# A change to a kernel

A Trainium2 kernel in raw Bass. Each change is traced through the code before it is run; then its result is given, and at the end why.

## The inputs

From the reference program:

~~~python
D_MODEL = 1024
BATCH = 1
SEQ = 256
DEPTH = 2
MEM_LEN = 256
DA_HEADS = 8
DA_HEAD_DIM = 64
DA_V_DIM = 2 * DA_HEAD_DIM
DA_WIDTH = DA_HEADS * DA_V_DIM
QK_WIDTH = DA_HEADS * 2 * DA_HEAD_DIM
LAMBDA_INIT_SCALE = 0.1
CONV_WIDTH = 512
CONV_K = 3
MEM_HEADS = 4
MEM_HEAD_DIM = 128
MEM_WIDTH = MEM_HEADS * MEM_HEAD_DIM
N_BRANCH = 3
ROPE_THETA = 10000.0
Q_BLOCK = 128
N_EXPERTS = 16
N_GROUPS = 4
EXPERTS_PER_GROUP = N_EXPERTS // N_GROUPS
TOP_K = 2
D_FF_EXPERT = 512
EXPERT_BLOCK = 128
LN_EPS = 1e-5
RMS_EPS = 1e-5
DEEPNORM_ALPHA = (2 * DEPTH) ** 0.25
DEEPNORM_BETA = (8 * DEPTH) ** -0.25
IN_SIZES = (QK_WIDTH, QK_WIDTH, DA_WIDTH, CONV_WIDTH, CONV_WIDTH, CONV_WIDTH, MEM_WIDTH, N_BRANCH * D_MODEL)
IN_COLS = sum(IN_SIZES)
IN_SPLITS = tuple(sum(IN_SIZES[:i + 1]) for i in range(len(IN_SIZES) - 1))
CTX_LEN = 256
GRID_W = 64
HEAD_DIM = 64
A_Q_HEADS = 6
A_KV_HEADS = 2
F_GROUPS = 4
F_GROUP_CH = 64
C_Q_HEADS = 6
C_KV_HEADS = 2
WINDOW = 128
NORM_EPS = 1e-6
def setup_inputs(seed=0):
    out = dict(first_inputs(seed))
    for name, value in second_inputs(seed + 1).items():
        if name != "x":
            out[name + "_2"] = value
    return out
def setup_inputs(seed=0):
    import zlib
    import numpy as np
    out = dict(_drawn_inputs(seed))
    spreads = {}
    factors = {'mem': 3.428,
     'lambda_q1': 8.0,
     'lambda_k1': 2.909,
     'lambda_q2': 6.58,
     'lambda_k2': 6.841,
     'diff_subln_g': 8.0,
     'w_mem_kv': 3.347,
     'w_br_mem': 3.481,
     'router_bias': 8.0,
     'b_ada_2': 3.621,
     'g_mix_2': 4.895,
     'q_norm_2': 8.0,
     'k_norm_2': 8.0,
     'sink_2': 8.0}
    for name, (base, spread) in spreads.items():
        noise = np.random.default_rng([zlib.crc32(name.encode()), seed]).standard_normal(out[name].shape)
        drawn = base * np.exp(spread * noise) if base else spread * noise
        out[name] = __import__('jax').numpy.asarray(drawn.astype(out[name].dtype))
    for name, factor in factors.items():
        out[name] = (out[name] * factor).astype(out[name].dtype)
    return out
~~~

## The kernel

This version passes the check below. Parts that the changes do not touch are left out, as marked.

~~~python
from contextlib import ExitStack, contextmanager
import math
import concourse.bass as bass
from concourse import mybir
ALU = mybir.AluOpType
ACT = mybir.ActivationFunctionType
F32 = mybir.dt.float32
I32 = mybir.dt.int32
AX_X = mybir.AxisListType.X
P = 128
D = 1024
DC = D // P
T = 256
TC = T // P
DEPTH = 2
HEADS = 8
MEM_HEADS = 4
# ... lines 18 to 24 stand in the diff
PER_GROUP = 4
# ... lines 26 to 29 left out
FK2 = FC2 // 2
# ... lines 31 to 36 stand in the diff
DOWN_BLOCKS = ((0, 3), (6, 4), (14, 4))
SLOTS = 64
PAIRS = EXPERTS // 2
RING = 6
TILE = 4096
HALF = T * D // P // 2
NEG = -1e30
ADA_TILES = 6 * D // 512
ADA_ROWS = 2 * ADA_TILES
ADA_LEAD = ADA_ROWS - 2
ADA_STEPS = (0, 1, 3, 5, 7, 9, 11, 13, 15, 17, 20, 21)
ALPHA = float((2 * DEPTH) ** 0.25)
LN_EPS = 1e-5
RMS_EPS = 1e-5
# ... lines 51 to 57 left out
OVER_INC = {"full_act": PAIRS // 2 + 6 * PAIRS, "read_act": PAIRS // 2 + 5 * PAIRS,
# ... lines 59 to 75 left out
    def next(self, name, n=1):
        self.k[name] = self.k.get(name, 0) + n
        return self.value(name)
# ... lines 79 to 82 left out
        before = dict(self.k)
# ... lines 84 to 93 left out
def build(nc, a, out):
    ctx = ExitStack()
    with ctx:
        def sb(name, shape, dt=F32):
            return ctx.enter_context(nc.sbuf_tensor(name, shape, dt))
# ... lines 99 to 108 left out
        s_full = {"act": sem("psum_full_for_act"), "dve": sem("psum_full_for_dve")}
        s_read = {"act": sem("psum_read_by_act"), "dve": sem("psum_read_by_dve")}
# ... lines 111 to 126 left out
        s_norm_v = sem("norm_out_by_vector")
        s_xtok = sem("token_rows_ready")
        s_square = sem("squares_ready")
# ... lines 130 to 132 left out
        s_norm = sem("norm_out_ready")
# ... lines 134 to 137 left out
        s_select = sem("selection_ready")
        s_rounds = sem("rounds_ready")
        s_sig = sem("sigmoid_ready")
        s_gate_read = sem("gate_product_read")
# ... lines 142 to 149 left out
        o_used = sem("overflow_weights_used")
# ... lines 151 to 160 left out
        s_keys = sem("memory_key_rows_ready")
# ... lines 162 to 175 left out
        ring = sb("ring", [P, RING, TILE])
        X = sb("X", [P, DC, 2 * T])
        memT = sb("memT", [P, DC, T])
        AR = sb("arena", [P, 18432])
# ... lines 180 to 186 stand in the diff
        behind = sb("behind", [P, P])
        cosT = sb("cosT", [P, T])
# ... lines 189 to 193 left out
        cond = sb("cond", [P, DC, ADA_LEAD + 32])
# ... lines 195 to 200 left out
        ln_eps = sb("ln_eps", [P, 1])
# ... lines 202 to 207 left out
        subg = sb("subg", [P, DEPTH])
        qk_norm = sb("qk_norm", [P, 2, DEPTH])
# ... lines 210 to 216 stand in the diff
            n = 1
            for s in shape:
                n *= s
            v = AR[:, start:start + n]
            if len(shape) == 2:
                v = v.rearrange("p (a b) -> p a b", a=shape[0])
            elif len(shape) == 3:
                v = v.rearrange("p (a b c) -> p a b c", a=shape[0], b=shape[1])
            return v
# ... lines 226 to 230 left out
        ang = view(14656, 6, T)
# ... lines 232 to 246 stand in the diff
        probT1 = [view(10248 + 512 * i, 4, P) for i in range(2)]
# ... lines 248 to 253 left out
        acc = view(8192, TC, D)
# ... lines 255 to 312 left out
        bank = [banks[:, i, :] for i in range(8)]
        block = ctx.enter_context(nc.Block())
        def lncol(which, l, c, n=1):
            return vecA[:, ds(16 * which + 8 * l + c, n)]
        def row_parts(ap):
            return ap.rearrange("p (q t) -> p q t", t=T)
        def settle(eng):
            eng.sem_inc(s_settled, 1)
        @block.sync
        def _(sp):
            C = Counts("sp")
            sp.dma_start(raw["x"], a["x"].rearrange("(c p) d -> p c d", p=P)).then_inc(s_x, 16)
            sp.sem_inc(s_free, RING)
            at = [0]
            held_by = {s: s - RING for s in range(RING)}
            def block_of(name, row):
                return a[name][ds(row, 1)].rearrange("a p n -> (a p) n")
            def tile(src, slot=None, start=0):
                s = at[0] % RING if slot is None else slot
                sp.wait_ge(s_free, RING + held_by[s] + 1)
                held_by[s] = at[0]
# ... lines 334 to 339 stand in the diff
                            sp.dma_start(raw[n], a[n].rearrange("(c p) d -> p c d", p=P)).then_inc(s_inputs, 16)
# ... lines 341 to 348 stand in the diff
                for c in (14, 15):
                    tile(block_of("w_in", l * 16 + c))
# ... lines 351 to 369 left out
                more = sp.value_load(rounds_i[0:1, 0:1])
                with sp.If(more >= 1):
                    sp.wait_ge(s_free, at[0] + RING)
                    settle(sp)
                    with sp.Fori(1, T // SLOTS) as rd:
                        with sp.Fori(0, PAIRS) as pr:
                            base = (l * (T // SLOTS - 1) + rd - 1) * PAIRS + pr
                            for i, name in enumerate(("w_exp_gate", "w_exp_up", "w_exp_down")):
                                for e in range(2):
                                    src = block_of(name, l * EXPERTS + pr * 2 + e)
                                    dst = ring[:, 2 * i + e, :]
# ... lines 381 to 447 left out
        N_OVER = T // SLOTS - 1
        def tokens2(l):
            return 2 * T if l < DEPTH - 1 else T
        Q_AT, K_AT, V_AT, F_AT = (0, 5), (3, 4), (8, 9), (10, 11)
# ... lines 452 to 471 left out
        def _(pe):
# ... lines 473 to 477 left out
            def mm(out, weights, moving, start, stop, more=False):
                ins = nc.tensor.matmul(out, weights, moving, start=start, stop=stop)
                if unsent[0] and (more or not stop):
                    ins.then_inc(s_free, unsent[0])
                    unsent[0] = 0
                return ins
# ... lines 484 to 487 left out
            def free(b):
                if b in last:
                    pe.wait_ge(*last.pop(b))
# ... lines 491 to 495 left out
            def all_read():
                release()
                wait_read("act")
                wait_read("dve")
                settle(pe)
                last.clear()
            def ring_bank(who):
                b = (0 if who == "act" else 2) + turn[who] % 2
                turn[who] += 1
                free(b)
                return b
# ... lines 507 to 593 left out
            def transposes(srcs, b, who):
                free(b)
                for i, s_ in enumerate(srcs):
                    ins = nc.tensor.transpose(bank[b][:, i * P:i * P + P], s_, ident[:])
                full(ins, b, who)
            def norm_sums(chunks, nt, mat, b, each=None):
                free(b)
                for c, ch in enumerate(chunks):
                    if each:
                        pe.wait_ge(each, C.next("square"))
                    ins = mm(bank[b][:, 0:nt], mat[:], ch, start=(c == 0), stop=(c == len(chunks) - 1))
                full(ins, b, "dve")
# ... lines 606 to 611 left out
            def square_step(squares, c, nt, b):
                pe.wait_ge(s_square, C.next("square"))
                sum_step(squares[:, c, 0:nt], c, nt, b)
            NORM_ORDER = (4, 0, 5, 1, 6, 2, 7, 3)
            def norm_chunk(k):
                if k < DC // 2:
# ... lines 618 to 637 stand in the diff
            def selections():
                pe.wait_ge(s_select, C.next("select"))
# ... lines 640 to 658 left out
            def rows_turned(row, banks_):
                by_vector, by_act = banks_
# ... lines 661 to 720 left out
            def expert_pairs():
# ... lines 722 to 732 left out
                def scatter(pr):
                    pe.wait_ge(*yex_copied[pr])
                    for i in range(2 * TC):
# ... lines 736 to 739 left out
                        for c0 in range(0, 512, width):
                            ins = mm(bank[b][:, c0:c0 + width], selT[:, pr, tc * P:tc * P + P],
                                     yex[:, nh * 512 + c0:nh * 512 + c0 + width], start=True, stop=True,
                                     more=(c0 + width < 512))
                        full(ins, b, "dve")
                def turned_selections():
                    for p2 in range(0, PAIRS, 2):
                        b = (7, 4)[(p2 // 2) % 2]
                        free(b)
                        for q in range(2):
                            for tc in range(TC):
                                ins = nc.tensor.transpose(bank[b][:, q * T + tc * P:q * T + tc * P + P],
                                                          selg2[:, tc, (p2 + q) * P:(p2 + q) * P + P], ident[:])
                        full(ins, b, "act")
# ... lines 754 to 759 stand in the diff
                        for k in range(DC):
                            if b == 0 and k % 4 == 0:
                                pe.wait_ge(*xg_copied[pr][k // 4])
# ... lines 763 to 793 left out
                    yex_copied.append(last[6])
# ... lines 795 to 802 stand in the diff
                    in2.append(slot(next_tile(), DC, 512))
                b = CTX_BANKS[n // 2]
                if n % 2 == 0:
                    free(b)
                for k in range(DC):
                    ins = mm(bank[b][:, (n % 2) * T:(n % 2) * T + T], in2[n // 4][:, k, (n % 4) * P:(n % 4) * P + P],
                             hctx[:, k, :], start=(k == 0), stop=(k == DC - 1))
                if n % 2:
                    full(ins, b, "act")
# ... lines 812 to 830 left out
            nc.tensor.transpose(bank[b][:, 128:224], stackB[0:96, :], ident[0:96, 0:96])
            full(nc.tensor.transpose(bank[b][:, 256:302], stackC[0:46, :], ident[0:46, 0:46]), b, "dve")
# ... lines 833 to 840 stand in the diff
                    tile_features(X, T, "dve")
# ... lines 842 to 848 stand in the diff
                tile_features(X, T, "dve")
# ... lines 850 to 862 stand in the diff
                def partial_sums(t):
                    w = slot(next_tile(), DC, 512)
                    if t == 0:
                        free(0)
                    at_row = ADA_LEAD - 2 * t
                    for k in range(DC):
                        g = k % 4
                        ins = mm(bank[0][32 * g:32 * g + 32, :], cond[:, k, at_row:at_row + 32], w[:, k, :],
                                 start=(t == 0 and k < 4), stop=(t == ADA_TILES - 1 and k >= 4))
                    if t == ADA_TILES - 1:
                        full(ins, 0, "act")
                    used()
# ... lines 875 to 881 left out
                exped, copied, summed = {}, {}, None
                for s in range(len(UNITS1) + 3):
                    if s < len(UNITS1):
# ... lines 885 to 889 left out
                        else:
# ... lines 891 to 897 stand in the diff
                                ins = mm(bank[b + c][:, 0:n * P], qT[r, h, n * P - P:n * P], kT[r, h, 0:n * P],
                                         start=True, stop=True, more=(c == 0))
                        ins.then_inc(s_scores, 1)
                        exped[s] = C.next("exp")
# ... lines 902 to 907 stand in the diff
                        free(6)
# ... lines 909 to 913 left out
                    if 0 <= s - 3 < len(UNITS1):
# ... lines 915 to 917 left out
                        for blk in range(TC if what == "mem" else 1):
                            for k in range(n):
                                values = vmem if what == "mem" else vtok
# ... lines 921 to 934 stand in the diff
                release()
# ... lines 936 to 984 left out
                full(mm(bank[5][:, 16:32], before[:], onehot[0][:, 1, :], start=False, stop=True), 5, "dve")
                free(6)
# ... lines 987 to 1022 stand in the diff
                square_step(h2, c, T, 4)
# ... lines 1024 to 1026 left out
            def row_unit(weights, tokens, sums, kh, lo_ready=None, hi_ready=None, sums_ready=None, each_used=None,
# ... lines 1028 to 1030 left out
                x_, c_ = tokens[:, :, 0:T], tokens[:, :, T:2 * T]
# ... lines 1032 to 1348 left out
        def _(act):
# ... lines 1350 to 1373 left out
            def take():
                act.wait_ge(s_full["act"], C.next("full_act"))
                b = turn[0] % 2
                turn[0] += 1
                return bank[b]
            def done(ins):
                ins.then_inc(s_read["act"], 1)
            def copy_chunk(dst, n=T, func=ACT.Copy, scale=1.0):
                done(fn(dst, take()[:, 0:n], func, scale=scale))
            def squares(chunks):
                for dst, src in chunks:
                    fn(dst, src, ACT.Square).then_inc(s_square, 1)
            def root(dst):
                act.wait_ge(s_var, C.next("var"))
                fn(dst, dst, ACT.Sqrt).then_inc(s_sqrt, 1)
# ... lines 1389 to 1391 left out
            def row_norm(src, t0, t1):
                act.wait_ge(s_var, C.next("var"))
                fn(rstd[:, t0:t1].unsqueeze(2), moments[:, t0:t1, 1:2], ACT.Sqrt, bias=ln_eps[:]).then_inc(s_sqrt, 1)
                act.wait_ge(s_moments, C.next("moments"))
# ... lines 1396 to 1405 stand in the diff
                    for c in range(DC):
                        fn(dst(i)[:, c, :], ident[:], ACT.Copy, scale=gate(c, i))
                    act.drain().then_inc(s_late_diag, 1)
            def first_product():
                act.wait_ge(s_full["act"], C.next("full_act"))
                n = C.next("unit", 6)
                if n > 6:
                    act.wait_ge(s_unit_read, n - 10)
                nc.scalar.copy(unit_first, bank[0][:]).then_inc(s_first, 1)
            def branch_gates():
                n = C.value("unit") - 6
                for nth, tc, half in ((1, 0, 0), (4, 0, 1), (5, 1, 1), (6, 1, 0)):
                    act.wait_ge(s_unit_read, n + nth)
                    g = gates[:, tc, 512 * half:512 * half + 512]
                    fn(g, g, ACT.Sigmoid).then_inc(s_branch_gate, 1)
# ... lines 1421 to 1436 left out
            def expert_pairs():
                def gathered():
                    for hb, b in ((0, 3), (1, 2)):
                        act.wait_ge(s_full["act"], C.next("full_act"))
                        done(nc.scalar.copy(xg[:, 4 * hb:4 * hb + 4, :], bank[b][:].rearrange("p (c s) -> p c s", c=4)))
                gathered()
                for pr in range(PAIRS):
                    act.wait_ge(s_full["act"], C.next("full_act"))
                    fn(sig1, bank[0][:], ACT.Sigmoid).then_inc(s_sig, 1)
                    if pr == 0:
                        for p2 in range(0, PAIRS, 2):
                            act.wait_ge(s_full["act"], C.next("full_act"))
                            done(nc.scalar.copy(selT[:, p2:p2 + 2, :].rearrange("p a t -> p (a t)"),
                                                bank[(7, 4)[(p2 // 2) % 2]][:]))
                    act.wait_ge(s_full["act"], C.next("full_act"))
                    done(nc.scalar.copy(hidT.rearrange("p a b -> p (a b)"), bank[2][:]))
                    if pr < PAIRS - 1:
                        gathered()
                    for nh in range(2):
                        act.wait_ge(s_full["act"], C.next("full_act"))
                        done(nc.scalar.copy(yex[:, 512 * nh:512 * nh + 512], bank[5 + nh][:]))
# ... lines 1458 to 1462 left out
            fn(cosT[:], ang[:, 1, :], ACT.Sin).then_inc(s_angle, 1)
            fn(sinT[:], ang[:, 0, :], ACT.Sin).then_inc(s_angle, 1)
            gate_copied(ccT)
            act.drain().then_inc(s_gate_copied, 1)
            for dst, t0 in ((memT, 0), (X, T)):
                for c in range(0, DC, 2):
                    done(nc.scalar.copy(dst[:, c:c + 2, t0:t0 + T], take()[:].rearrange("p (c t) -> p c t", c=2)))
# ... lines 1470 to 1479 stand in the diff
                        fn(hctx[:, c, :], hctx[:, c, :], ACT.Identity, scale=gmod[:, c, 1:2], bias=ada[:, 0, c, 1:2])
# ... lines 1481 to 1488 left out
                    act.drain().then_inc(s_gate_copied, 1)
# ... lines 1490 to 1502 stand in the diff
                        n = 4 if what == "mem" else n
                        act.wait_ge(s_full["act"], C.next("full_act"))
# ... lines 1505 to 1512 left out
                    if s == ADA_STEPS[-1]:
                        act.wait_ge(s_full["act"], C.next("full_act"))
# ... lines 1515 to 1543 left out
                fn(tiny[:, 34:36], tiny[:, 34:36], ACT.Exp).then_inc(s_logit_exp, 1)
                table_of(ACT.Sigmoid)
                expert_pairs()
# ... lines 1547 to 1564 stand in the diff
            def modulate(nt, shift):
                root(root2[:, 0:nt])
                for c in range(DC):
                    act.wait_ge(s_scaled, C.next("scaled"))
                    for j in range(nt // T):
                        ins = fn(h2[:, c, j * T:j * T + T], h2[:, c, j * T:j * T + T], ACT.Identity,
                                 scale=gmod[:, c, j:j + 1], bias=shift(c, j))
                    ins.then_inc(s_norm, 1)
            def row_first_copied(w=512):
                act.wait_ge(s_full["act"], C.next("full_act"))
                act.wait_ge(s_unit_read, C.next("unit", 6) - 10)
                nc.scalar.copy(first_p[:, 0:w], bank[0][:, 0:w]).then_inc(s_first, 1)
            def rows_normed(j, rows):
# ... lines 1578 to 1584 left out
                for tc in range(TC):
                    fn(rows[TC * j + tc][:, 0:2, :], XR[:, tc, 0:2, j * T:j * T + T], ACT.Copy,
                       scale=rstd[:, tc:tc + 1]).then_inc(s_late_rows_a, 1)
# ... lines 1588 to 1756 left out
        def _(dve):
# ... lines 1758 to 1760 left out
            tt, tsc, stt, drain = v.tensor_tensor, v.tensor_scalar, v.scalar_tensor_tensor, v.drain
            def take():
                dve.wait_ge(s_full["dve"], C.next("full_dve"))
                b = 2 + turn[0] % 2
                turn[0] += 1
                return bank[b]
            def filled():
                dve.wait_ge(s_full["dve"], C.next("full_dve"))
            def done(ins):
                ins.then_inc(s_read["dve"], 1)
            def quads(dst, src, sines):
                for q in range(4):
# ... lines 1773 to 1781 stand in the diff
                v.reciprocal(dst, dst)
                drain()
            def row_sum(src, sums, i, kh=KH):
                lo, hi, first, second = slice(0, kh), slice(kh, 2 * kh), slice(0, P), slice(P, T)
                part_ = lambda i: sums[:, kh * i:kh * i + kh, :]
                a, b, op = ((src[:, lo, second], src[:, hi, second], ALU.add), (part_(0), src[:, lo, first], ALU.subtract),
                            (src[:, lo, first], src[:, lo, second], ALU.subtract),
                            (src[:, hi, first], part_(1), ALU.subtract))[i]
                drain()
                tt(part_(i), a, b, op)
                if i == 3:
# ... lines 1793 to 1799 stand in the diff
                b11, b21, b12, b22 = unit_tiles(sa, kh)
# ... lines 1801 to 1807 stand in the diff
                        drain()
# ... lines 1809 to 1815 stand in the diff
                tile_sum(1, sa, kh)
# ... lines 1817 to 1834 left out
            def row_stats(src, tc, half):
                drain()
                v.bn_stats(stats[:, tc, 6 * half:6 * half + 6], src[:, tc, 512 * half:512 * half + 512])
            def row_norm(src, t0, t1):
# ... lines 1839 to 1847 left out
                drain().then_inc(s_moments, 1)
# ... lines 1849 to 1858 stand in the diff
                    tt(sel[:, tc, :, :], slot_no[:].unsqueeze(1).to_broadcast([P, EXPERTS, SLOTS]),
# ... lines 1860 to 1864 left out
                drain().then_inc(s_select, 1)
            def accumulate(then=None):
                for i in range(2 * TC):
                    tc, half = divmod(i, 2)
                    part_ = acc[:, tc, 512 * half:512 * half + 512]
                    filled()
                    done(tt(part_, part_, bank[(7, 4)[i % 2]][:], ALU.add))
                    if then:
                        then(acc, tc, half)
            def expert_pair():
                dve.wait_ge(s_sig, C.next("sig"))
                tt(hid, sig1, bank[0][:], ALU.mult).then_inc(s_gate_read, 1)
# ... lines 1877 to 1880 left out
            def expert_pairs():
                for pr in range(PAIRS):
                    dve.wait_ge(s_sig, C.next("sig"))
                    tt(hid, sig1, bank[0][:], ALU.mult).then_inc(s_gate_read, 1)
                    drain()
                    filled()
# ... lines 1887 to 1893 stand in the diff
            for c in range(0, DC, 2):
# ... lines 1895 to 1936 left out
            def conditions():
# ... lines 1938 to 1944 left out
                for l in range(DEPTH):
# ... lines 1946 to 1951 stand in the diff
                        if l == DEPTH - 1 and dst is qT and h == 4:
# ... lines 1953 to 1959 left out
                        if l == DEPTH - 1 and dst is kT:
                            tt(hctx[:, h, :], X[:, h, T:2 * T], part[:, 0:T], ALU.mult).then_inc(s_scaled, 1)
# ... lines 1962 to 1987 left out
                drain().then_inc(s_conv, 1)
# ... lines 1989 to 2006 stand in the diff
                        what, h, n = UNITS1[s]
# ... lines 2008 to 2052 left out
                for i in range(4):
# ... lines 2054 to 2060 stand in the diff
                    stt(o_, o_, subg[:, ds(l, 1)], r, ALU.mult, ALU.mult)
# ... lines 2062 to 2066 left out
                def gated(tc, half, c):
                    tt(c, c, rows(gates)(tc, half), ALU.mult)
                    drain()
                    tt(rows(merged)(tc, half), rows(merged)(tc, half), c, ALU.add).then_inc(s_merged, 1)
                branch = lambda tc, half: ((unit_done, unit_two), (unit_three, unit_first))[tc][half]
                unit(UNIT_SLOTS[l][4], rows(gates), more=(head_variances,),
                     filler=(lambda: head_norm(0), lambda: head_norm(1)))
# ... lines 2074 to 2155 left out
                drain().then_inc(s_select, 1)
# ... lines 2157 to 2165 left out
                drain().then_inc(s_rounds, 1)
# ... lines 2167 to 2176 stand in the diff
                        drain()
                        selections()
                        with C.loop(dve, PAIRS, "over pair"):
# ... lines 2180 to 2197 stand in the diff
                    if scale0 is not None:
# ... lines 2199 to 2201 left out
                for c in range(DC):
                    if scale0 is not None:
                        tt(h2[:, c, 0:nt], X[:, c, 0:nt], root2[:, 0:nt], ALU.mult).then_inc(s_scaled, 1)
                    else:
                        stt(h2[:, c, 0:nt], X[:, c, 0:nt], lncol(which, 0, c), root2[:, 0:nt], ALU.mult, ALU.mult) \
                            .then_inc(s_norm, 1)
            before2 = DEPTH * 84
            def held(u):
                s_ = u % 3
                dve.wait_ge(s_loaded[s_], 16 * (before2 // RING + 1 + u // 3 + 1))
# ... lines 2212 to 2671 left out
    rows = k // P
# ... lines 2673 to 2688 left out
    rows = down.reshape(FC2, P, D).transpose(1, 0, 2)
    tiles = []
    for c0, kh in DOWN_BLOCKS:
        for half in range(2):
# ... lines 2693 to 2715 left out
~~~

## The check

Each version is built for the chip and then run in the instruction-level simulator with its race detector on. The run must end, and the outputs must be finite and agree with the reference within bounds. A version can fail by a data race, a semaphore race, a deadlock, NaN or inf, wrong values, a read of memory that it has not written, or a refusal by the build. The simulator fills memory that was never written with NaN and refuses most reads of bytes that still belong to an earlier tile.

## Change 1, to the kernel above

~~~diff
--- before.py
+++ after.py
@@ -18,7 +18,7 @@
 CONV = 512
 CC = CONV // P
 TAPS = 3
-UNIT_AT = ((6, 9, 11, 12, 27, 30, 32), (4, 9, 11, 12, 27, 30, 32))
+UNIT_AT = ((6, 9, 11, 12, 27, 30, 32), (6, 11, 13, 0, 27, 30, 32))
 ROWS_SUMMED = 5
 FIRST_TILES = ((6, 7, 0, 1, 2, 3, 4, 5, 8, 12, 13), (0, 1, 2, 3, 4, 5, 6, 7, 8, 12, 13))
 EXPERTS = 16
@@ -31,6 +31,8 @@
 KH = DC // 2
 DOWN_PLACES = ((2, 0, 1, 5), (2, 1, 5, 0))
 X_BANKS, CTX_TURN_BANKS = ((7, 0), (3, 2)), ((7, 6), (3, 2))
+LN2_BANKS = ((7, 6), (4, 5))
+LOAD_PAIR = 3
 UNIT_SLOTS = [[(84 * l + i) % 6 for i in UNIT_AT[l]] for l in range(DEPTH)]
 LATE_SLOTS = [(2, 0, 1, 3, 4, 5)[i % 6] for i in range(3 + 2 + FU2 + 6)]
 LATE_UNITS = tuple((512, 4 * u, 4) for u in range(FU2 // 2)) + ((256, 4 * (FU2 // 2), 2),)
@@ -180,7 +182,6 @@
         ident = sb("ident", [P, P])
         ones = sb("ones", [P, P])
         mean_d = sb("mean_d", [P, P])
-        mean_v = sb("mean_v", [P, P])
         mean_h = sb("mean_h", [P, P])
         before = sb("before", [P, P])
         causal = sb("causal", [P, P])
@@ -210,7 +211,8 @@
         gmod = sb("gmod", [P, DC, 2])
         tiny = sb("tiny", [P, 64])
         rounds_i = sb("rounds_i", [1, 1], I32)
-        wsums = sb("wsums", [P, 3 * FK2 * P])
+        wsums = sb("wsums", [P, 2 * TC * D])
+        vmem = sb("vmem", [P, TC, CONV])
         hctx = wsums[:, 0:DC * T].rearrange("p (c t) -> p c t", c=DC)
         xres = wsums[:, DC * T:DC * T + TC * D].rearrange("p (a d) -> p a d", a=TC)
         def view(start, *shape):
@@ -232,15 +234,16 @@
         qT, kT = view(0, HEADS, T), view(2048, HEADS, T)
         vtok = view(4096, TC, D)
         cbT = qmT = view(6144, CC, T)
-        ccT = kmT = view(7168, CC, T)
+        ccT = view(7168, CC, T)
+        kmT = [view(7168, CC, T), memT[:, 0:CC, :]]
         zT = view(8192, CC, T + TAPS - 1)
-        vmem = view(8192, TC, CONV)
         oT = view(11272, HEADS, T)
         ymT = view(13320, MEM_HEADS, T)
         gates = view(9224, TC, D)
         merged = view(14344, TC, D)
         mergedT = view(0, DC, T)
-        conv_sums, mem_sums, key_rows = view(7168, 8, P), view(11272, 16, P), view(13320, TC, CONV)
+        conv_sums, key_rows = view(7168, 8, P), view(13320, TC, CONV)
+        mem_sums = [view(11272, 16, P), wsums[:, TC * D:2 * TC * D].rearrange("p (k t) -> p k t", t=P)]
         x_sums1, x_sums2, o_sums = (view(at_, 16, P) for at_ in (11272, 4096, 6144))
         unit_first, unit_two, unit_three, unit_done = (view(at_, 512) for at_ in (16904, 16392, 17416, 4096))
         probs1 = [view(9224 + 512 * i, 2, 2 * P) for i in range(2)]
@@ -334,6 +337,9 @@
                 at[0] += 1
                 sp.dma_start(ring[:, s, start:start + src.shape[1]], src).then_inc(s_loaded[s], 16)
             for l in range(DEPTH):
+                if l:
+                    for c in (0, 1):
+                        tile(block_of("w_mem_kv", l * 2 + c))
                 for i, c in enumerate(FIRST_TILES[l]):
                     if l == 0 and i == 2:
                         for n in ("mem", "ctx_2"):
@@ -341,8 +347,9 @@
                         sp.wait_ge(s_params, PARAM_DMAS * 16)
                     tile(block_of("w_in", l * 16 + c))
                 tile(block_of("w_br_conv", l))
-                for c in (0, 1):
-                    tile(block_of("w_mem_kv", l * 2 + c))
+                if l == 0:
+                    for c in (0, 1):
+                        tile(block_of("w_mem_kv", l * 2 + c))
                 tile(block_of("w_in", l * 16 + 9))
                 for c in range(ADA_TILES):
                     tile(block_of("w_ada_2", l * ADA_TILES + c))
@@ -618,20 +625,21 @@
                     pe.wait_ge(s_norm, C.next("norm"))
                 else:
                     pe.wait_ge(s_norm_v, C.next("norm_v"))
-            def turned_rows(src, tc):
+            def turned_rows(src, tc, banks_=(7, 6)):
+                by_vector, by_act = banks_
                 n = C.next("turned_rows", DC // 2)
                 pe.wait_ge(s_rows_v, C.next("rows_v"))
-                free(7)
+                free(by_vector)
                 for j in range(4):
-                    ins = nc.tensor.transpose(bank[7][:, j * P:j * P + P], src[:, tc, (4 + j) * P:(5 + j) * P], ident[:])
+                    ins = nc.tensor.transpose(bank[by_vector][:, j * P:j * P + P], src[:, tc, (4 + j) * P:(5 + j) * P], ident[:])
                 ins.then_inc(s_full["dve"], 1)
-                last[7] = (s_norm_v, n)
+                last[by_vector] = (s_norm_v, n)
                 pe.wait_ge(s_rows_a, C.next("rows_a"))
-                free(6)
+                free(by_act)
                 for j in range(4):
-                    ins = nc.tensor.transpose(bank[6][:, j * P:j * P + P], src[:, tc, j * P:(1 + j) * P], ident[:])
+                    ins = nc.tensor.transpose(bank[by_act][:, j * P:j * P + P], src[:, tc, j * P:(1 + j) * P], ident[:])
                 ins.then_inc(s_full["act"], 1)
-                last[6] = (s_norm, n)
+                last[by_act] = (s_norm, n)
             def token_rows(tc):
                 for c0 in (0, 4):
                     transposes([X[:, c0 + j, tc * P:tc * P + P] for j in range(4)], ring_bank("act"), "act")
@@ -754,6 +762,10 @@
                 pe.wait_ge(s_select, C.next("select"))
                 gather(0)
                 for pr in range(PAIRS):
+                    if pr == LOAD_PAIR:
+                        pe.wait_ge(s_rounds, C.next("rounds"))
+                        settle(pe)
+                        more = pe.value_load(rounds_i[0:1, 0:1])
                     for b in (0, 1):
                         free(b)
                         w = [slot(next_tile(), DC, FF1) for e in range(2)]
@@ -795,8 +807,7 @@
                 def last_scatter():
                     scatter(PAIRS - 1)
                     pe.wait_ge(*last.pop(0))
-                    all_read()
-                return last_scatter
+                return more, last_scatter
             in2 = []
             def context_chunk(n):
                 if n % 4 == 0:
@@ -833,8 +844,15 @@
             ring_bank("dve")
             for n in ("mem", "ctx_2"):
                 turned_input(n, "act")
+            def turned_keys(tc):
+                pe.wait_ge(s_keys, C.next("keys"))
+                transposes([key_rows[:, tc, h * P:h * P + P] for h in range(MEM_HEADS)], ring_bank("act"), "act")
+            def memory_unit(l, summed, between=None):
+                unit(memT, mem_sums[l], summed=summed, between=between, last_but_one=lambda: turned_keys(0))
             for l in range(DEPTH):
                 tile_features(X, T, "dve", fresh=(l > 0))
+                if l:
+                    turned_keys(1)
                 if l == DEPTH - 1:
                     norm_sums([hctx[:, c, :] for c in range(DC)], T, mean_d, 5, s_square)
                 for t in range(3):
@@ -842,7 +860,7 @@
                 if l:
                     for tc in range(TC):
                         token_rows(tc)
-                unit(X, x_sums1, summed=ROWS_SUMMED * l + 1)
+                unit(X, x_sums1, summed=ROWS_SUMMED * l + 1 + l)
                 if l:
                     tile_features(X, T, "act")
                     tile_features(X, T, "act")
@@ -850,13 +868,12 @@
                 unit(X, x_sums1)
                 release()
                 pe.wait_ge(s_conv, C.next("conv"))
-                unit(cbT, conv_sums, summed=ROWS_SUMMED * l + 2, kh=CC // 2)
-                def turned_keys(tc):
-                    pe.wait_ge(s_keys, C.next("keys"))
-                    transposes([key_rows[:, tc, h * P:h * P + P] for h in range(MEM_HEADS)], ring_bank("act"), "act")
-                unit(memT, mem_sums, summed=ROWS_SUMMED * l + 3, last_but_one=lambda: turned_keys(0))
+                unit(cbT, conv_sums, summed=ROWS_SUMMED * l + 2 + l, kh=CC // 2)
+                if l == 0:
+                    memory_unit(l, 3)
                 tile_features(X, T, "act")
-                turned_keys(1)
+                if l == 0:
+                    turned_keys(1)
                 all_read()
                 pe.wait_ge(s_cond, 1)
                 pe.wait_ge(s_unit_read, C.value("unit_read"))
@@ -891,7 +908,7 @@
                             pe.wait_ge(s_exp, exped[s - 2])
                         for c in range(2):
                             if what == "mem":
-                                ins = mm(bank[b + c][:, 0:T], qmT[:, h, c * P:c * P + P], kmT[:, h, :],
+                                ins = mm(bank[b + c][:, 0:T], qmT[:, h, c * P:c * P + P], kmT[l][:, h, :],
                                          start=True, stop=True, more=(c == 0))
                             else:
                                 r = slice(64 * c, 64 * c + 64)
@@ -902,6 +919,8 @@
                     if summed:
                         fold(summed)
                         summed = None
+                    if s in ADA_STEPS[:-1]:
+                        partial_sums(ADA_STEPS.index(s))
                     if 0 <= s - 2 < len(UNITS1):
                         what, h, n = UNITS1[s - 2]
                         pe.wait_ge(s_probs, C.next("probs"))
@@ -921,14 +940,13 @@
                                 ins = mm(bank[7][:, blk * P:blk * P + P], values[:, k, h * P:h * P + P],
                                          probT1[(s - 3) % 2][:, blk * TC + k, :], start=(k == 0), stop=(k == n - 1))
                         full(ins, 7, "dve")
-                    if s in ADA_STEPS:
-                        partial_sums(ADA_STEPS.index(s))
-                        if s == ADA_STEPS[-1]:
-                            summed = last[0]
+                    if s == ADA_STEPS[-1]:
+                        partial_sums(ADA_TILES - 1)
+                        summed = last[0]
                 pe.wait_ge(s_exp, exped[len(UNITS1) - 1])
                 def head_sums():
                     for hp in range(HEADS // 2):
-                        norm_sums([view(2048 + 512 * hp, 512)], 512, mean_v, 4 + hp % 2, s_square)
+                        norm_sums([view(2048 + 512 * hp, 512)], 512, mean_d, 4 + hp % 2, s_square)
                 unit(X, x_sums2, summed=ROWS_SUMMED * l + 4, between=head_sums)
                 token_blocks(ymT)
                 unit(X, x_sums2)
@@ -987,36 +1005,40 @@
                 mm(bank[6][:, 0:16], ones[:], onehot[0][:, 0, :], start=True, stop=False)
                 full(mm(bank[6][:, 0:16], ones[:], onehot[0][:, 1, :], start=False, stop=True), 6, "dve")
                 pe.wait_ge(*xtok_copied)
-                last_scatter = expert_pairs()
-                pe.wait_ge(s_rounds, C.next("rounds"))
-                settle(pe)
-                more = pe.value_load(rounds_i[0:1, 0:1])
+                more, last_scatter = expert_pairs()
                 begun = (dict(C.k), dict(last), unsent[0])
-                with pe.If(more >= 1):
+                with pe.If(more < 1):
                     last_scatter()
+                    pe.sem_inc(o_used, PAIRS * N_OVER)
+                    pe.sem_inc(s_full["act"], OVER_INC["full_act"] * N_OVER)
+                    pe.sem_inc(s_full["dve"], OVER_INC["full_dve"] * N_OVER)
+                held = dict(last)
+                with pe.Else():
+                    C.k, unsent[0] = dict(begun[0]), begun[2]
+                    last.clear()
+                    last.update(begun[1])
+                    last_scatter()
+                    all_read()
                     with C.loop(pe, N_OVER, "round") as rd:
                         selections()
                         with C.loop(pe, PAIRS, "over pair") as pr:
                             pe.wait_ge(o_loaded, ((l * N_OVER + rd) * PAIRS + pr) * 96 + 96)
                             expert_pair(pr, lambda i: i, lambda n: None)
                             pe.drain().then_inc(o_used, 1)
-                ended = dict(C.k)
-                with pe.Else():
-                    C.k, unsent[0] = dict(begun[0]), begun[2]
-                    last.clear()
-                    last.update(begun[1])
-                    last_scatter()
-                    C.k = ended
-                    pe.sem_inc(o_used, PAIRS * N_OVER)
-                    pe.sem_inc(s_full["act"], OVER_INC["full_act"] * N_OVER)
-                    pe.sem_inc(s_full["dve"], OVER_INC["full_dve"] * N_OVER)
-                all_read()
+                last.clear()
+                last.update(held)
+                settle(pe)
+                def normed_rows_turned():
+                    for tc in range(TC):
+                        turned_rows(acc, tc, LN2_BANKS[tc])
                 if l == DEPTH - 1:
                     pe.wait_ge(s_ctx, 1)
                     context_chunk(0)
-                for tc in range(TC):
-                    turned_rows(acc, tc)
-            for n in range(1, 4):
+                    context_chunk(2)
+                    normed_rows_turned()
+                else:
+                    memory_unit(l + 1, 1 + ROWS_SUMMED * (l + 1), normed_rows_turned)
+            for n in (1, 3):
                 context_chunk(n)
             C.next("norm", DC)
             for c in range(DC):
@@ -1396,10 +1418,10 @@
                 for tc in range(t0, t1):
                     fn(src[:, tc, 0:512], src[:, tc, 0:512], ACT.Identity, scale=rstd[:, tc:tc + 1],
                        bias=nbias[:, tc:tc + 1]).then_inc(s_rows_a, 1)
-            def turned_rows(which, l, tc):
+            def turned_rows(which, l, tc, b=6):
                 act.wait_ge(s_full["act"], C.next("full_act"))
                 for c in range(DC // 2):
-                    fn(X[:, c, tc * P:tc * P + P], bank[6][:, c * P:c * P + P], ACT.Identity,
+                    fn(X[:, c, tc * P:tc * P + P], bank[b][:, c * P:c * P + P], ACT.Identity,
                        scale=lncol(which, l, c), bias=lncol(which + 1, l, c)).then_inc(s_norm, 1)
             def gain_diags(dst, gate):
                 for i in range(2):
@@ -1470,10 +1492,14 @@
             act.wait_ge(s_lam, 1)
             fn(lamsum, lamsum, ACT.Exp).then_inc(s_lam_exp, 1)
             fn(tiny[:, 16:32], tiny[:, 0:16], ACT.Sigmoid).then_inc(s_lam_exp, 1)
+            def keys_copied(l, tc):
+                done(nc.scalar.copy(kmT[l][:, :, tc * P:tc * P + P], take()[:].rearrange("p (h t) -> p h t", h=MEM_HEADS)))
             for l in range(DEPTH):
                 if l == DEPTH - 1:
+                    keys_copied(l, 0)
                     for c in range(DC):
                         fn(hctx[:, c, :], X[:, c, T:2 * T], ACT.Square).then_inc(s_square, 1)
+                    keys_copied(l, 1)
                     root(part[:, 0:T])
                     for c in range(DC):
                         act.wait_ge(s_scaled, C.next("scaled"))
@@ -1490,13 +1516,13 @@
                 first_product()
                 branch_gates()
                 first_product()
-                first_product()
-                def keys_copied(tc):
-                    done(nc.scalar.copy(kmT[:, :, tc * P:tc * P + P], take()[:].rearrange("p (h t) -> p h t", h=MEM_HEADS)))
-                keys_copied(0)
+                if l == 0:
+                    first_product()
+                    keys_copied(l, 0)
                 for c in range(MEM_HEADS):
                     copy_chunk(qmT[:, c, :], scale=float(P) ** -0.5)
-                keys_copied(1)
+                if l == 0:
+                    keys_copied(l, 1)
                 for s in range(len(UNITS1) + 2):
                     if 0 <= s - 2:
                         what, _, n = UNITS1[s - 2]
@@ -1547,18 +1573,20 @@
                 act.wait_ge(s_rounds, C.next("rounds"))
                 settle(act)
                 more = act.value_load(rounds_i[0:1, 0:1])
-                with act.If(more >= 1):
+                with act.If(more < 1):
+                    act.drain().then_inc(s_sig, PAIRS * N_OVER)
+                    act.sem_inc(s_read["act"], OVER_INC["read_act"] * N_OVER)
+                with act.Else():
                     with C.loop(act, N_OVER, "round"):
                         selections()
                         with C.loop(act, PAIRS, "over pair") as pr:
                             expert_pair(pr)
-                with act.Else():
-                    act.drain().then_inc(s_sig, PAIRS * N_OVER)
-                    act.sem_inc(s_read["act"], OVER_INC["read_act"] * N_OVER)
                 table_of(ACT.Sqrt)
+                if l < DEPTH - 1:
+                    first_product()
                 row_norm(acc, 0, TC)
                 for tc in range(TC):
-                    turned_rows(2, l, tc)
+                    turned_rows(2, l, tc, LN2_BANKS[tc][1])
             def squares2(dst, nt):
                 for c in range(DC):
                     fn(dst[:, c, 0:nt], X[:, c, 0:nt], ACT.Square).then_inc(s_square, 1)
@@ -1773,9 +1801,9 @@
                     i, o = slice(32 * q, 32 * q + 32), slice(32 * (q ^ 1), 32 * (q ^ 1) + 32)
                     ins = tt(dst[o], src[i], sines[i], ALU.mult)
                 return ins
-            def variance(b, dst, eps, w):
+            def variance(b, dst, eps, w, scale=1.0):
                 filled()
-                done(tsc(dst, bank[b][:, 0:w], eps, None, ALU.add))
+                done(tsc(dst, bank[b][:, 0:w], scale, eps, ALU.mult, ALU.add))
                 drain().then_inc(s_var, 1)
             def inverse(dst):
                 dve.wait_ge(s_sqrt, C.next("sqrt"))
@@ -1793,7 +1821,7 @@
                     drain().then_inc(s_row_sums, 1)
             def unit_tiles(sa, kh):
                 if kh == KH:
-                    return [ring[:, sa + i // 2, 2048 * (i % 2):2048 * (i % 2) + 2048] for i in range(4)]
+                    return [ring[:, (sa + i // 2) % RING, 2048 * (i % 2):2048 * (i % 2) + 2048] for i in range(4)]
                 w = ring[:, sa, :].rearrange("p (k n) -> p k n", k=2 * kh)
                 return [w[:, kh * (i % 2):kh * (i % 2) + kh, 512 * (i // 2):512 * (i // 2) + 512] for i in range(4)]
             def tile_sum(i, sa, kh):
@@ -1801,7 +1829,7 @@
                 out_, a, b = ((b11, b12, b11), (b12, b22, b12), (b22, b22, b11), (b21, b22, b21))[i]
                 tt(out_, a, b, ALU.subtract)
                 drain().then_inc(s_tile_sums, 1)
-            def unit(sa, dst, each=None, more=(), filler=(), kh=KH):
+            def unit(sa, dst, each=None, more=(), filler=(), kh=KH, second_filled=False):
                 def finished(ins, tc, half):
                     ins.then_inc(s_unit_read, 1)
                     if each:
@@ -1809,7 +1837,8 @@
                         each(tc, half, dst(tc, half))
                 dve.wait_ge(s_first, C.next("first"))
                 tile_sum(0, sa, kh)
-                filled()
+                if not second_filled:
+                    filled()
                 finished(tt(dst(0, 0), unit_first, bank[1][:], ALU.add), 0, 0)
                 for do in more:
                     do()
@@ -1849,10 +1878,10 @@
                 for tc in range(t0, t1):
                     tsc(src[:, tc, 512:D], src[:, tc, 512:D], moments[:, tc, 0:1], rstd[:, tc:tc + 1],
                         ALU.subtract, ALU.mult).then_inc(s_rows_v, 1)
-            def turned_rows(which, l, tc):
+            def turned_rows(which, l, tc, b=7):
                 filled()
                 for c in range(DC // 2, DC):
-                    tsc(X[:, c, tc * P:tc * P + P], bank[7][:, (c - 4) * P:(c - 3) * P], lncol(which, l, c),
+                    tsc(X[:, c, tc * P:tc * P + P], bank[b][:, (c - 4) * P:(c - 3) * P], lncol(which, l, c),
                         lncol(which + 1, l, c), ALU.mult, ALU.add).then_inc(s_norm_v, 1)
             def selections():
                 for tc in range(TC):
@@ -1887,7 +1916,7 @@
                     done(tt(hid, hid, bank[1][:], ALU.mult))
                     if pr:
                         accumulate()
-            for m, x_ in ((ones, 1.0), (mean_d, 1.0 / D), (mean_v, 1.0 / P), (cond, 0.0), (ln_eps, LN_EPS)):
+            for m, x_ in ((ones, 1.0), (mean_d, 1.0 / D), (cond, 0.0), (ln_eps, LN_EPS)):
                 v.memset(m[:], x_)
             v.memset(tiny[:, 62:63], NORM_EPS)
             drain().then_inc(s_ones, 1)
@@ -1946,6 +1975,15 @@
                     tsc(qk_norm[:, 0, l:l + 1], vecC[:, 42 + l:43 + l], 0.125, None, ALU.mult)
                     v.tensor_copy(qk_norm[:, 1, l:l + 1], vecC[:, 44 + l:45 + l])
                 drain().then_inc(s_cond, 1)
+            def memory_summed(l):
+                for i in range(4):
+                    row_sum(memT, mem_sums[l], i)
+            def memory_unit(l, second_filled=False):
+                def key_row(tc, half, c):
+                    if half == 0:
+                        drain().then_inc(s_keys, 1)
+                unit(UNIT_SLOTS[l][3], lambda tc, half: (key_rows, vmem)[half][:, tc, :], each=key_row,
+                     second_filled=second_filled)
             for l in range(DEPTH):
                 for dst, scale in ((qT, 0.125), (kT, 1.0)):
                     for h in range(HEADS):
@@ -1989,18 +2027,13 @@
                 def conv_summed():
                     for i in range(4):
                         row_sum(cbT, conv_sums, i, CC // 2)
-                def memory_summed():
-                    for i in range(4):
-                        row_sum(memT, mem_sums, i)
                 def conv_gated(tc, half, c):
                     tt(c, c, rows(gates)(tc, half), ALU.mult)
-                def key_row(tc, half, c):
-                    if half == 0:
-                        drain().then_inc(s_keys, 1)
                 unit(UNIT_SLOTS[l][1], rows(gates), filler=(conv_summed,))
                 dve.wait_ge(s_branch_gate, C.next("branch_gate", 2 * TC))
-                unit(UNIT_SLOTS[l][2], rows(merged), each=conv_gated, filler=(memory_summed,), kh=CC // 2)
-                unit(UNIT_SLOTS[l][3], lambda tc, half: (key_rows, vmem)[half][:, tc, :], each=key_row)
+                unit(UNIT_SLOTS[l][2], rows(merged), each=conv_gated, filler=() if l else (lambda: memory_summed(0),), kh=CC // 2)
+                if l == 0:
+                    memory_unit(l)
                 to_fold = None
                 for s in range(len(UNITS1) + 3):
                     if s < len(UNITS1):
@@ -2054,7 +2087,7 @@
                     row_sum(X, x_sums2, i)
                 def head_variances():
                     for i, (r, _) in enumerate(heads):
-                        variance(4 + i % 2, r, RMS_EPS, 512)
+                        variance(4 + i % 2, r, RMS_EPS, 512, D / P)
                 def head_norm(i):
                     r, o_ = heads[i]
                     inverse(r)
@@ -2167,10 +2200,18 @@
                 dve.wait_ge(s_xtok, C.next("xtok"))
                 tsc(acc, xtok, ALPHA, None, ALU.mult)
                 drain()
+                if l < DEPTH - 1:
+                    memory_summed(l + 1)
                 expert_pairs()
                 more = dve.value_load(rounds_i[0:1, 0:1])
                 begun = dict(C.k)
-                with dve.If(more >= 1):
+                with dve.If(more < 1):
+                    accumulate(row_stats)
+                    drain().then_inc(s_read["dve"], OVER_INC["read_dve"] * N_OVER)
+                    dve.sem_inc(s_gate_read, PAIRS * N_OVER)
+                    dve.sem_inc(s_select, N_OVER)
+                with dve.Else():
+                    C.k = dict(begun)
                     accumulate()
                     with C.loop(dve, N_OVER, "round"):
                         tsc(flat(position), flat(position), float(-SLOTS), None, ALU.add)
@@ -2180,18 +2221,14 @@
                             expert_pair()
                     for i in range(2 * TC):
                         row_stats(acc, i // 2, i % 2)
-                ended = dict(C.k)
-                with dve.Else():
-                    C.k = dict(begun)
-                    accumulate(row_stats)
-                    C.k = ended
-                    drain().then_inc(s_read["dve"], OVER_INC["read_dve"] * N_OVER)
-                    dve.sem_inc(s_gate_read, PAIRS * N_OVER)
-                    dve.sem_inc(s_select, N_OVER)
                 row_norm(acc, 0, TC)
+                if l < DEPTH - 1:
+                    filled()
                 for tc in range(TC):
-                    turned_rows(2, l, tc)
+                    turned_rows(2, l, tc, LN2_BANKS[tc][0])
                 C.next("norm", 2 * DC)
+                if l < DEPTH - 1:
+                    memory_unit(l + 1, second_filled=True)
             dve.wait_ge(s_tables2, 64)
             def rms(nt, which, l, scale0, b=0):
                 for c in range(DC):
~~~

### Trace

1. Hunks in order.
- UNIT_AT[1] becomes (6, 11, 13, 0, 27, 30, 32). LN2_BANKS and LOAD_PAIR are added.
- mean_v is removed. wsums shrinks to 4096 columns. vmem gets its own tensor. kmT and mem_sums become per-layer lists.
- SP loads layer 1's w_mem_kv first.
- PE: turned_rows takes banks. rounds_i is read at pair 3. `all_read()` leaves last_scatter. The memory unit of layer 1 runs at the end of layer 0. Ada partial sums move inside a step. head_sums uses mean_d. The If and Else swap, and the closing all_read becomes `settle(pe)`. Context chunks run 0, 2, then 1, 3.
- ACT: keys_copied, first_product and turned_rows follow, and If and Else swap.
- DVE: variance gains a scale, unit_tiles wraps modulo RING, memory_summed and memory_unit move, and If and Else swap.

2. Do the ring positions agree? Layer 1 tiles: w_mem_kv at 0, 1; FIRST_TILES at 2 to 12; w_br_conv at 13; w_in 9 at 14; ada at 15 to 26; w_in 14, 15 at 27, 28. The V unit (c 4, 5) is at 6, 7, slots 0, 1. Columns 12, 13 are at 11, 12, slots 5 and 0, and `(sa + i // 2) % RING` gives 5, 5, 0, 0. Conv is at 13, slot 1. Memory is at 0, slot 0. All agree with UNIT_AT.

3. Row sums. Layer 0 counts x 1, conv 2, mem 3, x2 4, o 5. Layer 1's memory sum comes next on DVE, and PE asks for 1 + 5 = 6. Then x is 5 + 1 + 1 = 7, conv 8, x2 5 + 4 = 9. These match `memory_summed(l + 1)` before expert_pairs and the empty conv filler when l is 1.

4. mem_sums[1] is wsums[2048:4096], the bytes of xres. Is xres still wanted when DVE writes there? The definition of xtok is left out. DVE's own read of xtok precedes a drain. Layer 1's token_rows transposes follow the memory unit on PE, so an ACT copy of them waits for matmuls that come after the reads of mem_sums[1]. hctx is the other half. Nothing printed conflicts.

5. kmT[1] is memT[:, 0:4, :]. May ACT write it while the unit still reads memT? turned_keys(0) is called at last_but_one, and keys_copied(1, 0) then writes the low chunks. tile_sum 3 makes b21 = b22 - b21, the factor paired with the high chunks of the second tokens, memT[:, 4:8, 128:256]. If that product is the last, the low chunks are no longer read. The PE product order is left out, but the block algebra points that way. keys 1 are transposed after the whole unit.

6. key_rows occupies 13320 to 14344; x_sums1 occupies 11272 to 13320 and gates ends at 11272. Until turned_keys(1) these do not cross. vmem no longer shares bytes with acc at 8192. The new sizes add 1024 and remove 128 + 128 columns, 3072 bytes net; the complete SBUF total cannot be formed, since many sb lines are left out.

7. The variance scale: mean_d gives sum/1024, times D / P = 8, so sum/128, as mean_v did. `tsc(dst, bank, scale, eps, mult, add)` is legal with one PSUM input. Ada: ADA_STEPS[:-1] gives t = 0 to 10 and the last call gives 11, so start and stop are unchanged.

8. Handshake of the moved unit. PE: product 1 (full act), product 2 (full dve), then normed_rows_turned. ACT: first_product, row_norm, turned_rows on banks 6 and 5. DVE: row_norm, filled for product 2, turned_rows on banks 7 and 4, then the unit with second_filled. The first wait of row_norm does not need product 3, so no cycle appears. The same placement serves head_sums and `more`.

9. Context chunks 0 and 2 are now both live while banks 7, 6, 4, 5 are written. CTX_BANKS is left out, so this cannot be settled. The has_written bits are harmless, as each half-bank finishes before the next start.

10. The early value_load at pair 3 waits for s_rounds. DVE raises it before it waits for xtok and enters expert_pairs, so it arrives. PE needs no later DVE work for it.

11. The non-overflow branch on PE. Formerly last_scatter ended in all_read, with waits for ACT and DVE to have read everything, and then `pe.sem_inc(s_full["dve"], OVER_INC["full_dve"] * N_OVER)` ran. Now it is `scatter(PAIRS - 1)`, `pe.wait_ge(*last.pop(0))`, then the three sem_inc lines. What orders those increments behind the scatter's four `full(ins, b, "dve")`?
- The banks are 7, 4, 7, 4. free() for the third and fourth blocks waits for the first and second to be read, so at least blocks 3 and 4 are outstanding.
- last.pop(0) concerns bank 0, whose readers were ACT's sigmoid and DVE's hid product of pair 7. They finished before the down product, so this wait says nothing about blocks 3 and 4.
- There is no drain. ACT writes `act.drain().then_inc(s_sig, ...)` and DVE `drain().then_inc(s_read["dve"], ...)` in the same place, and PE's over loop uses `pe.drain().then_inc(o_used, 1)`.

12. Does issue order save it? The Trainium skill, under PSUM, says that a sequencer-only instruction waits only for dispatch of earlier engine instructions, so its increment can fire while a matmul is in flight. With the count at k before the scatter, DVE's accumulate waits for k+1 to k+4. After k+2, the bulk increment can lift s_full["dve"] far past k+4 while block 3 or 4 is still being written. DVE then reads bank 7 or 4 early: the same wait can be met by two different increments.

13. s_full["act"] in the same branch: scatter waits for `yex_copied[pr]`, the last ACT read, so no ACT wait is pending. Only the DVE semaphore is exposed.

14. The overflow branch keeps all_read before its rounds. Afterwards `last` is the held map with smaller thresholds. Banks 7 and 4 are next written after s_rows_v, which follows accumulate. Banks 0 and 1 were read before the down products. This path looks sound.

15. Weighing: the exposed increment of step 11 is met in layer 0 whenever no expert overflows, and what protected it, all_read, is gone. A semaphore race is the forecast, with a PSUM data race as its consequence. The doubt is whether the detector treats a bare PE sem_inc as ordered behind earlier matmuls, and whether the inputs take this branch in some layer. CTX_BANKS and SBUF space are smaller, unseen risks.

Verdict before the run: it fails with a semaphore race (chance of passing: 40 in 100).

### Result

The version failed with a semaphore race.

~~~text
SemaphoreRace: PE (I-2621) increments semaphore 114:psum_full_for_dve from 145 to 265 and is not ordered after DVE (I-10787)'s wait for it >= 144, which can be met by PE (I-2615) (incremented it to 144) and also by this update: on hardware the wait may pass after either.
~~~

## Trying a fix

Step 11 found this fault. PE's `pe.sem_inc(s_full["dve"], OVER_INC["full_dve"] * N_OVER)` is I-2621, from 145 to 265; DVE's wait for 144, in I-10787, is the scatter's third block, counted by I-2615. The increment must follow the matmuls' completion, so it belongs on a PE drain.

~~~diff
--- before.py
+++ after.py
@@ -1012,5 +1012,5 @@
                     pe.sem_inc(o_used, PAIRS * N_OVER)
                     pe.sem_inc(s_full["act"], OVER_INC["full_act"] * N_OVER)
-                    pe.sem_inc(s_full["dve"], OVER_INC["full_dve"] * N_OVER)
+                    pe.drain().then_inc(s_full["dve"], OVER_INC["full_dve"] * N_OVER)
                 held = dict(last)
                 with pe.Else():
~~~

The drain completes after the scatter's matmuls, so the increment by 120 follows those to 144 and 145 that DVE's waits count, which makes it safe without waiting for DVE. All counts stay as they were, and no space is added. The bare increment of `s_full["act"]` follows the wait on `yex_copied`. The risk is a second fault in the moved memory unit or in the left-out bank lists, since the run stopped before that code. Chance of passing: 66 in 100.

The patched version passed the check.

The pass confirms that the race is gone (the patched version was not run on a chip). The patch cures the fault. It gives up issuing PE's next work while the last scatter products finish. "The increment must follow the matmuls' completion" is too strict: following DVE's waits would also do. PE's bare `s_full["act"]` line needed no mending. The pass does not test the overflow branch by itself.

## Why change 1 failed

An increment that a wait did not count is safe when ordered after that wait, or after the increments that the wait counted; it races when ordered after neither and the wait can also be met by it. The pair of conflicting increments comes from the message, and the Trainium skill's PSUM page supplies the mechanism. Before the change, `all_read()` and its `wait_read("dve")` put DVE's waits first.

On a chip, which was not tried, DVE could read bank 7 or 4 too early, giving wrong sums or a bank collision.

The trace in hindsight. The forecast was right, and steps 11 and 12 decided it.

Step 11 has one false phrase, "at least blocks 3 and 4 are outstanding". The truth is at most those two, since `free(b)` for the third and fourth blocks waits until the first and second are read.

Step 5 rested on a product order not printed. Step 9 left `CTX_BANKS` open, and step 4 the definition of `xtok`. The patched version keeps those arrangements, so the check accepts them on the path that the inputs take.

Both doubts of step 15 are answered. The inputs reach this branch, and the checker did not order the bare PE increment behind the earlier matmuls: putting it on a drain was the only edit, and the race went.

To carry over. When a branch credits a semaphore in bulk for skipped work, and again when a wait before it is removed, check that the credit is ordered after each smaller wait still open, or after the completion of the increments which that wait counts. A wait for a read that came before those waits, or a bare `sem_inc` issued behind matmuls, shows neither; a drain of the engine that made those increments, carrying the credit, supplies the second.
